# A change to a kernel

A Trainium2 kernel in Tile for eight cores. Each change is traced through the code before it is run; then its result is given, and at the end why.

## The inputs

From the reference program:

~~~python
D_MODEL = 1024
BATCH = 1
SEQ = 1024
DEPTH = 1
DEC_BATCH = 1
DEC_SEQ = 256
PAST_LEN = 128
N_META = 16
ATTN_WIDTH = 512
HYENA_WIDTH = D_MODEL - ATTN_WIDTH
N_HEADS = 4
QK_NOPE = 128
QK_ROPE = 64
V_HEAD = ATTN_WIDTH // N_HEADS
Q_LORA = 256
KV_LORA = 128
ROPE_BASE = 10000.0
Q_BLOCK = 128
HYENA_ORDER = 2
SHORT_CONV = 3
FILTER_EMB = 33
FILTER_BANDS = (FILTER_EMB - 1) // 2
FILTER_HIDDEN = 64
N_FILTERS = HYENA_ORDER * 2 * HYENA_WIDTH
DECAY_TARGET = 1e-2
FAST_DECAY_PCT = 0.3
SLOW_DECAY_PCT = 1.5
D_FF = 4 * D_MODEL
NORM_EPS = 1e-6
IN_COLS = Q_LORA + KV_LORA + QK_ROPE + (HYENA_ORDER + 1) * HYENA_WIDTH
kernel_name = "hymba_mla_hyena_encoder"
~~~

The reference program's inputs, by name, type and shape, before any split over the cores:

~~~text
x_prompt: bfloat16 [1, 1024, 1024]
x_sample: bfloat16 [1, 256, 1024]
meta_tokens: bfloat16 [16, 1024]
pre_mix_g: bfloat16 [1, 1024]
w_in: bfloat16 [1, 1024, 1984]
q_norm_g: bfloat16 [1, 256]
w_uq: bfloat16 [1, 256, 768]
kv_norm_g: bfloat16 [1, 128]
w_ukv: bfloat16 [1, 128, 1024]
conv_w: bfloat16 [1, 3, 1536]
f_w1: bfloat16 [1, 33, 64]
f_b1: bfloat16 [1, 64]
f_freq: bfloat16 [1, 64]
f_w2: bfloat16 [1, 64, 64]
f_b2: bfloat16 [1, 64]
f_w3: bfloat16 [1, 64, 2048]
f_decay: bfloat16 [1, 2048]
hy_bias: bfloat16 [1, 2, 512]
attn_out_g: bfloat16 [1, 512]
hy_out_g: bfloat16 [1, 512]
w_o: bfloat16 [1, 1024, 1024]
post_mix_g: bfloat16 [1, 1024]
pre_mlp_g: bfloat16 [1, 1024]
w_ff1: bfloat16 [1, 1024, 4096]
w_ff2: bfloat16 [1, 4096, 1024]
post_mlp_g: bfloat16 [1, 1024]
~~~

## The kernel

This version passes the check below. Parts that the changes do not touch are left out, as marked.

~~~python
import numpy as np
from concourse import mybir
import concourse.bass as bass
from concourse.replica_groups import get_cc_xor_peer_info
F32, BF, F16 = mybir.dt.float32, mybir.dt.bfloat16, mybir.dt.float16
ACT = mybir.ActivationFunctionType
OP = mybir.AluOpType
AX = mybir.AxisListType
GROUP = [list(range(8))]
EPS = 1e-6
LP, LS = 1040, 272
TP, NTP, TS, NTS = 106, 5, 72, 2
WP, WS = TP * NTP, TS * NTS
HC = WP // 2
CU = WP + 2 + WS + 2
SOFF = WP + 2
SB_ = 1045
SIZES = {
    'wu': (3072, 0, 6),
    'hjs': (1024, 8, 8),
    'hjp': (1024, 8, 8),
    'xo1': (2048, 0, 0),
# ... lines 23 to 100 left out
    'kss': (512, 2, 7),
    'PT': (8192, 2, 7),
    'PTm': (1024, 2, 7),
    'sm': (160, 2, 7),
    'mxm': (16, 2, 7),
    'smeta': (256, 2, 7),
    'Pt0': (4160, 2, 7),
    'Pt1': (2080, 0, -1),
    'cx': (1024, 2, 7),
    'oS': (2560, 0, -1),
    'qas': (256, 2, 7),
    'qrs': (256, 2, 7),
    'Ps': (544, 2, 7),
    'PTs': (768, 2, 7),
    'cxs': (256, 2, 7),
    'sqo': (1280, 0, -1),
    'ro': (640, 2, 7),
    'mx': (2560, 2, 9),
# ... lines 119 to 140 left out
    'hbA': (1024, 9, 9),
    'hbB': (1024, 9, 9),
    'hbS': (512, 9, 9),
    'zgA': (2048, 11, 12),
    'zgB': (2048, 11, 12),
    'zgS': (1024, 11, 12),
    'oA': (1024, 11, 12),
    'oB': (1024, 11, 12),
    'oSm': (512, 11, 12),
    'gA': (8192, 10, 12),
    'gB': (8192, 10, 12),
    'gS': (4096, 10, 12),
    'dgc': (2304, 1, 6),
    'hid': (10240, 10, 11),
}
INSIDE = {'wqr': ('PT', 0), 'wukT': ('PT', 2048), 'qn': ('PT', 3072), 'qt': ('PT', 4352), 'Pt1': ('Pt0', 2080), 'oS': ('Pt0', 0), 'sqo': ('Pt0', 2560)}
def _plan():
    placed, offs = [], {}
    for nm, (n, a, b) in sorted(SIZES.items(), key=lambda kv: (-(kv[1][2] - kv[1][1] >= 6), -kv[1][0])):
        if nm in INSIDE:
            continue
        n = (n + 31) // 32 * 32
        cands = sorted([0] + [o + m for o, m, _, _ in placed])
        for o in cands:
            if all(o + n <= o2 or o2 + m2 <= o or b < a2 or b2 < a for o2, m2, a2, b2 in placed):
                break
        placed.append((o, n, a, b))
        offs[nm] = o
    for nm, (host, o) in INSIDE.items():
        offs[nm] = offs[host] + o
    return offs
def input_shard_spec():
    every = ("core_a", "core_b", "hbm")
    return {"x_prompt": (None, every, None), "x_sample": (None, every, None), "hy_bias": (None, None, every)}
def _dft(L, T, nt, rows):
    W, H = T * nt, L // 2
# ... lines 177 to 188 left out
    for m in (ci, si):
        m[H:] = 0
    out = np.zeros((6, rows, nt, W), np.float16)
    for q, m in enumerate((ce, se, co, so, ci, si)):
        out[q, :T] = m.reshape(nt, T, W).transpose(1, 0, 2)
    return out
def _feats(L, pos):
    t = np.clip(pos, 0, None) / (L - 1.0)
    w = 2.0 * np.pi * pos / L
    f = np.linspace(1e-4, 15, 16)[:, None]
    return np.concatenate([t[None], np.cos(f * w[None]), -np.sin(f * w[None])], 0)
def _tables():
# ... lines 201 to 205 left out
    for L, T, nt, o in ((LP, TP, NTP, 0), (LS, TS, NTS, 5)):
# ... lines 207 to 212 left out
    e64 = np.eye(64)
    fold = np.block([[e64, e64], [e64, -e64]])
    dup = np.block([[e64, e64], [e64, e64]])
    mats = np.concatenate([eye, -eye, fold, dup], 1).astype(np.float16)
    inv = 1.0 / (10000.0 ** (np.arange(0, 64, 2) / 64.0))
    rope = np.zeros((8, 128, 176), np.float32)
    for r in range(8):
        pos = np.concatenate([16 + 128 * r + np.arange(128), 16 + 32 * r + np.arange(32), np.arange(16)])
        ang = pos[None, :] * inv[:, None]
        c, s = np.cos(ang), np.sin(ang)
        rope[r] = np.concatenate([c, c, -s, s], 0)
    q = np.arange(128)
    pats = np.concatenate([(q[:, None] % m == q[None, :] % m) for m in (64, 32)], 1).astype(np.float32)
    return feats, tv, mats, rope, pats
ORDER = (
    "ks k0 hs hp u1 la wt u0 at ta u2 k1 mi u2 la la la hp la la u2 u2 u2 la u0 hp u0 u2 u0 at ta ta ta "
    "ta u1 hs hs hp hp ta at ta ta ta ta ta u0 ks at ta at at ta ta k0 k0 hp hp at hp ta ks ks ks ks hs "
    "ks hs hp hs hp hp hs hs u0 hs hp hp at at at h3 h0 h0 hs hs h0 h0 h0 hs hs h1 wt h2 k1 hs at at hs "
    "hs h1 at at at h1 h1 u1 h2 h2 h2 u1 k1 hp hp h2 hp h1 h3 h3 hp hp h3 h3 u1 hp at hp hp at u1 wt wt "
    "wt hs at hs hs hs at w3 at w3 mi mi mi "
).split()
def _span(a):
    (ps, pn), rest = a.ap[0], a.ap[1:]
    p0, f0 = divmod(a.offset, ps) if ps else (0, a.offset)
    lo = f0 + sum(min(0, st * (n - 1)) for st, n in rest)
    hi = f0 + sum(max(0, st * (n - 1)) for st, n in rest) + 1
    return p0, p0 + pn, lo, hi
class _Model:
    def __init__(self):
        self.clk = {"pe": 0.0, "act": 0.0, "dve": 0.0, "pool": 0.0}
        self.writes, self.reads, self.avail, self.slots = {}, {}, {}, {}
        self.last = 0.0
        self.owner = {}
    def slot(self, kind, n, name):
        self.owner[name] = {}
        q = self.slots.setdefault(kind, [])
        if len(q) >= n:
            self.avail[name] = self.released(q[-n])
        q.append(name)
    def released(self, name):
        return max([r[4] for r in self.reads.get(name, [])] + [w[4] for w in self.writes.get(name, [])] + [0.0])
    def free(self, kind, n):
        q = self.slots.get(kind, [])
        return self.released(q[-n]) if len(q) >= n else 0.0
    def land(self, a, t):
        self.writes.setdefault(a.name, []).append((*_span(a), t, "dma"))
    def psum_owner(self, eng, ins, t):
        for a in ins:
            if a.name in self.owner:
                for who, e in self.owner[a.name].items():
                    if who != eng:
                        t = max(t, e + 0.13)
        return t
    def run(self, eng, outs, ins, cost):
        t = self.clk[eng]
        for group, tables in ((ins, (self.writes,)), (outs, (self.writes, self.reads))):
            for a in group:
                p0, p1, lo, hi = _span(a)
                t = max(t, self.avail.get(a.name, 0.0))
                for table in tables:
                    for q0, q1, l2, h2, e, who in table.get(a.name, ()):
                        if q0 < p1 and p0 < q1 and l2 < hi and lo < h2:
                            t = max(t, e + (0.0 if who == eng == "pe" else 0.12 if who == eng else 0.15))
        if eng != "pe":
# ... lines 277 to 284 left out
        for a in outs:
            sp = _span(a)
            inside = lambda r: sp[0] <= r[0] and r[1] <= sp[1] and sp[2] <= r[2] and r[3] <= sp[3]
            for table in (self.writes, self.reads):
                table[a.name] = [r for r in table.get(a.name, ()) if not inside(r)]
            self.writes[a.name].append((*sp, end, eng))
        if eng != "pe":
            self.last = max(self.last, end)
        return end
class _Engine:
    MODELLED = {"matmul", "activation", "copy", "mul", "tensor_copy", "tensor_tensor", "tensor_scalar", "scalar_tensor_tensor", "tensor_reduce", "reciprocal", "memset"}
    def __init__(self, real, name, model):
        self.real, self.nm, self.model = real, name, model
    def __getattr__(self, op):
# ... lines 299 to 301 left out
        def call(*args, **kw):
            aps = [a for a in args if isinstance(a, bass.AP)]
            outs, ins = aps[:1], aps[1:]
            for k_, a in kw.items():
                if isinstance(a, bass.AP):
                    (outs if k_ in ("out", "accum_out") else ins).append(a)
# ... lines 308 to 315 left out
            elif self.nm == "act":
                cost = (0.05 if op in ("copy", "mul") else 0.16) + 0.00083 * cols + (0.09 if len(outs) > 1 else 0)
            else:
                wide = any(a.dtype == F32 for a in outs + ins if a.ap[1:] and int(np.prod([n for st, n in a.ap[1:]])) > 1)
                cost = (0.06 if cols > 4 else 0.12) + cols * (0.00105 if wide else 0.00053)
                if self.nm == "pool":
                    cost = 0.1 + cols * (0.0014 if op != "tensor_scalar" else 0.0037)
            self.model.run(self.nm, outs, ins, cost)
            return f(*args, **kw)
        return call
def kernel(tc, ins, outs):
    nc = tc.nc
    feats_np, tv_np, mats_np, rope_np, pats_np = _tables()
    d_dp = nc.inline_tensor(_dft(LP, TP, NTP, 112), name="dft_p")
    d_ds = nc.inline_tensor(np.ascontiguousarray(_dft(LS, TS, NTS, 80).transpose(1, 0, 2, 3)), name="dft_s")
    d_feats = nc.inline_tensor(feats_np, name="feats_c")
    d_tv = nc.inline_tensor(tv_np, name="tv_c")
    d_mats = nc.inline_tensor(mats_np, name="mats_c")
    d_rope = nc.inline_tensor(rope_np, name="rope_c")
    d_pats = nc.inline_tensor(pats_np, name="pats_c")
    sync = nc.sync
    model = _Model()
    act, dve, pool, pe = (_Engine(e, n_, model) for e, n_ in ((nc.scalar, "act"), (nc.vector, "dve"), (nc.gpsimd, "pool"), (nc.tensor, "pe")))
    def mm(out, lhsT, rhs, start=True, stop=True, skip=False):
        return pe.matmul(out, lhsT, rhs, start=start, stop=stop, skip_group_check=skip)
    from contextlib import ExitStack
    es = ExitStack()
    with es:
# ... lines 344 to 349 left out
        rl = es.enter_context(tc.sbuf_pool(name="rl", bufs=3))
        ps1 = es.enter_context(tc.psum_pool(name="ps1", bufs=4))
        ps2 = es.enter_context(tc.psum_pool(name="ps2", bufs=2))
        big = es.enter_context(tc.sbuf_pool(name="big", bufs=1))
        offs = _plan()
        made = {}
        def TL(shape, dt, name, first=True):
            if name in made:
                return made[name]
            n = (2 if dt != F32 else 4) * int(np.prod(shape[1:]))
            assert n <= SIZES[name][0], (name, n)
            made[name] = big.tile(shape, dt, name=name, tag=name, offset=offs[name])
            return made[name]
        pending = {}
        def bank():
            q = model.slots.get("b", [])
            if len(q) >= 4 and q[-4] in pending:
                pending[q[-4]]()
            t = ps1.tile([128, 512], F32, name="bk", tag="bk")
            model.slot("b", 4, t[:].name)
            return t
        def dbl():
            t = ps2.tile([128, 2, 512], F32, name="db", tag="db")
            model.slot("d", 2, t[:].name)
            return t
        SYNC_DEP = mybir.DependencyInfo(mybir.DependencyClass.Sync, mybir.DependencyReason.DATA)
        chain = []
        def after(inst, other):
            tc.add_manual_dep(inst.ins, other.ins.name, SYNC_DEP, reason="load order")
        def bulk(out, in_, gate=None):
            i_ = sync.dma_start(out=out, in_=in_)
            if len(chain) >= 3:
                after(i_, chain[-3])
            if gate is not None:
                after(i_, gate)
            chain.append(i_)
            return i_
        mats = cst.tile([128, 512], F16, name="mats")
        I16, NI16, FM, DUP = (mats[:, 128 * i:128 * (i + 1)] for i in range(4))
        ones = cst.tile([128, 512], BF, name="ones")
        dve.memset(ones[:], 1.0)
        epsT = cst.tile([128, 1], F32, name="epsT")
# ... lines 392 to 397 left out
        vecB = TL([11, 128], BF, name="vecB")
        vecC = TL([32, 128], BF, name="vecC")
        tv = TL([128, 21], F32, name="tv")
        ft = TL([33, 2, WP + WS], F16, name="ft")
# ... lines 402 to 408 left out
        vrow = {}
        def rows(q, tile_, base, lst):
            rowi = 0
            for nm, n in lst:
                q.dma_start(out=tile_[rowi:rowi + n, :], in_=ins[nm][0].rearrange("(k p) -> k p", p=128))
                vrow[nm] = base + rowi
                rowi += n
        sync.dma_start(out=xo1[:], in_=ins["x_prompt"][0, :, :])
        act.dma_start(out=mats[:], in_=d_mats[:, :])
        rows(act, vecA, 0, (("pre_mix_g", 8),))
        dve.memset(fw2[:], 0.0)
        sync.dma_start(out=xo2[0:32, :], in_=ins["x_sample"][0, :, :])
        sync.dma_start(out=xo2[32:48, :], in_=ins["meta_tokens"][:, :])
        def load_wc(hf):
            sync.dma_start(out=wc[:, hf:hf + 4, 0:448], in_=ins["w_in"][0, hf * 128:(hf + 4) * 128, 0:448].rearrange("(k p) c -> p k c", p=128))
        load_wc(0)
        pid = sync.partition_id()
        sync.dma_start(out=dcr[:], in_=ins["f_decay"][:, :].rearrange("k (q c) -> k q c", q=4)[:, :, bass.ds(pid * 64, 64)])
        def load_wu(g):
            sync.dma_start(out=wu[:, :, g, :],
                           in_=ins["w_in"][0, :, 448 + 512 * g:448 + 512 * (g + 1)].rearrange("(k p) c -> p k c", p=128)[:, :, bass.ds(pid * 64, 64)])
# ... lines 430 to 434 left out
        vrow["conv"], vrow["hyb"] = 11, 20
        def strips(gate):
            cw = ins["conv_w"][0].rearrange("j (g c) -> j g c", g=3)
            after(sync.dma_start(out=vecB[0:9, 0:64], in_=ins["conv_w"][0].rearrange("j (g c) -> (j g) c", g=3)[:, bass.ds(pid * 64, 64)]), gate)
            for j in range(3):
                sync.dma_start(out=vecB[3 * j:3 * j + 3, 64:128], in_=cw[2 - j, :, bass.ds(pid * 64, 64)])
            sync.dma_start(out=vecB[9:11, :].rearrange("o (r c) -> o r c", r=2), in_=ins["hy_bias"][0].unsqueeze(1).to_broadcast([2, 2, 64]))
            load_wu(0)
            for hf in (0, 64):
                sync.dma_start(out=fw3[hf:hf + 64, :, :],
                               in_=ins["f_w3"][0].rearrange("k (q c) -> k q c", q=4)[:, :, bass.ds(pid * 64, 64)])
            load_wu(1)
            sync.dma_start(out=rope[:], in_=d_rope[bass.ds(pid, 1), :, :].rearrange("a p c -> (a p) c"))
        def pool_loads():
            for i, nm in enumerate(("f_b1", "f_freq", "f_b2")):
                pool.dma_start(out=vecF[i:i + 1, :].rearrange("p (r c) -> p r c", r=2), in_=ins[nm][:, :].unsqueeze(1).to_broadcast([1, 2, 64]))
            pool.dma_start(out=ft[:], in_=d_feats[:, :, :])
        vrow["q_norm_g"], vrow["kv_norm_g"] = 8, 10
        vt = cst.tile([128, 64], F32, name="vt")
        vtF = cst.tile([128, 4], F32, name="vtF")
        def flip(dst, src, n):
            b_ = bank()
            mm(b_[:, 0:n], src[:, :], I16[0:n, 0:n])
            dve.tensor_copy(dst, b_[:, 0:n])
        def V(nm, i=0, n=1):
            return vt[:, vrow[nm] + i:vrow[nm] + i + n]
        def warm(n):
            b_ = bank()
            for _ in range(n):
                mm(b_[:, :], ones[:, 0:128], ones[:, :])
        def colnorm(dst, sq_parts, n, dim):
            b_ = bank()
            for i, sp in enumerate(sq_parts):
                mm(b_[:, 0:n], ones[:, 0:128], sp, start=i == 0, stop=i == len(sq_parts) - 1)
            ms = rot_ln.tile([128, 176], F32, name="lg")
            act.activation(ms[:, 0:n], b_[:, 0:n], ACT.Ln, scale=1.0 / dim, bias=epsT[:, 0:1])
            act.activation(dst, ms[:, 0:n], ACT.Exp, scale=-0.5)
        def rstd(dst, src, P, dim):
            ms = rot.tile([128, 1], F32, name="ms")
            act.activation(ms[0:P, :], src, ACT.Ln, scale=1.0 / dim, bias=epsT[0:P, 0:1])
            act.activation(dst, ms[0:P, :], ACT.Exp, scale=-0.5)
        def adv(gen, n=1):
            for _ in range(n):
                if next(gen, gen) is gen:
                    return False
            return True
        streams, names = [], {}
        flags = {}
        def busy(eng, d):
            pass
        kinds = {}
        def named(nm, gen):
            names[id(gen)] = nm
            return gen
        def uses(kind, gen):
            kinds[id(gen)] = kind
            return gen
        def run_streams():
            for o in ORDER:
                if o[0] == "w" and o[1:].isdigit():
                    warm(int(o[1:]))
                    continue
                g_ = next(g_ for g_ in streams if names[id(g_)] == o)
                next(g_, None)
            for g_ in list(streams):
                assert next(g_, None) is None, names[id(g_)]
        TABLES = "natural_log_exp_and_others"
        act.preload_act_table_set(TABLES)
        scr = cst.tile([128, 8, 8], BF, name="scr")
# ... lines 504 to 512 left out
        CF = WP + WS
        MAGIC = 12582912.0
        fpar = cst.tile([128, 3], F32, name="fpar")
# ... lines 516 to 524 left out
        def xnorm(xt, P):
            junk = rot.tile([128, 1024], BF, name="junk")
            ss = rot.tile([128, 1], F32, name="ss")
            act.activation(junk[0:P, :], xt[0:P, :], ACT.Square, accum_out=ss[0:P, :])
            rs = rot.tile([128, 1], F32, name="rs")
            rstd(rs[0:P, :], ss[0:P, :], P, 1024)
            return rs
        def xscale(xt, P, c0, rs):
            dg = rot.tile([128, 128], F16, name="dg")
            dve.tensor_scalar(dg[0:P, 0:P], I16[0:P, 0:P], rs[0:P, :], None, OP.mult)
            for kk in range(2):
                b = bank()
                for k in range(4):
                    mm(b[:, k * P:(k + 1) * P], xt[0:P, (kk * 4 + k) * 128:(kk * 4 + k + 1) * 128], dg[0:P, 0:P])
                i_ = dve.tensor_tensor(aown[:, kk * 4:kk * 4 + 4, c0:c0 + P], b[:, 0:4 * P].rearrange("p (k t) -> p k t", k=4),
                                       V("pre_mix_g", kk * 4, 4).unsqueeze(2).to_broadcast([128, 4, P]), OP.mult)
            return i_
# ... lines 542 to 552 left out
        def decay(dst, T, o, i):
            for ab in range(2):
                bias = tv[0:T, 14 + o + i:15 + o + i] if ab else 0.0
                act.activation(dst[:, i, ab, :], adc[0:T, :], ACT.Exp, scale=tv[0:T, 7 * ab + o + i:7 * ab + o + i + 1], bias=bias)
# ... lines 557 to 567 left out
        def wrap_in(pieces, bias):
            for pt, lo, n in pieces:
                act.activation(fy[:, lo:lo + n], pt, ACT.Identity, scale=fpar[:, 0:1], bias=bias)
        def wrap():
            dve.tensor_scalar(fr[:], fy[:], MAGIC, MAGIC, OP.add, OP.subtract)
            dve.tensor_tensor(fy[:], fy[:], fr[:], OP.subtract)
# ... lines 574 to 606 left out
        act.preload_act_table_set(TABLES)
        model.clk["act"] += 1.28
        sq1 = TL([128, 2, 160], BF, name="sq1")
        act.activation(sq1[:].rearrange("p m t -> p (m t)"), cq[:, 0:320], ACT.Square)
        cc.wait_inc(cc.sems[0], n1, acquire=[aTp])
        cc.wait_inc(cc.sems[1], n2, acquire=[aTs])
        model.land(aTp, 13.0)
        model.land(aTs, 14.6)
        rq = TL([128, 160], F32, name="rq")
        rk = TL([128, 176], F32, name="rk")
# ... lines 617 to 620 left out
        pats = cst.tile([128, 256], F32, name="pats")
        def latents():
            yield "at", 14.0
            flip(vt[:, 8:11], vecK, 3)
            flip(vt[:, 11:22], vecB, 11)
            colnorm(rk[:], [sq2[:]], 176, 128)
            for q in (2, 5, 8):
                dve.tensor_scalar(dgc[:, q, :], I16, V("conv", q), None, OP.mult)
            flags["dgc2"] = model.last + 0.13
            yield 0.1, ()
            dve.tensor_tensor(kvo[:, 1, :], ck[:, 176:352], rope[:], OP.mult)
            k_done = dve.scalar_tensor_tensor(kvo[:, 0, :], ck[:, 0:176], V("kv_norm_g"), rk[:], OP.mult, OP.mult)
            n3 = cc.remote_dma_broadcast_einops(kva[:], kvo[:, :, 0:160], remote_sem=cc.sems[2], repeat="R p a t -> S p R a t")
            loads(k_done)
            model.last = 0.0
            for i in (1, 2):
                decay(dcP, TP, 0, i)
                flags["decP%d" % i] = model.last + 0.13
            yield 0.1, ()
            colnorm(rq[:], [sq1[:, 0, :], sq1[:, 1, :]], 160, 256)
            for m in range(2):
                dve.scalar_tensor_tensor(cqn[:, m, :], cq[:, m * 160:(m + 1) * 160], V("q_norm_g", m), rq[:], OP.mult, OP.mult)
            for q in (0, 3, 6, 1, 4, 7):
                pool.tensor_scalar(dgc[:, q, :], I16, V("conv", q), None, OP.mult)
            for o_ in range(2):
                pool.tensor_scalar(dgb[:, o_, :], I16, V("hyb", o_), None, OP.mult)
            flags["dgc0"] = flags["dgc1"] = model.clk["pool"] + 0.13
            flags["cqn"] = model.clk["dve"] + 0.13
            model.last = 0.0
            for i in (3, 4):
                decay(dcP, TP, 0, i)
                flags["decP%d" % i] = model.last + 0.13
            yield 0.0, ()
            rows(pool, vecC, 22, (("attn_out_g", 4), ("hy_out_g", 4), ("post_mix_g", 8), ("pre_mlp_g", 8), ("post_mlp_g", 8)))
            pool.dma_start(out=pats[:], in_=d_pats[:, :])
            for i in range(2):
                decay(dcS, TS, 5, i)
            yield 0.0, (), "decS"
            yield "at", 19.0
            cc.wait_inc(cc.sems[2], n3, acquire=[kva[:]])
            model.land(kva[:], 19.0)
            ec.close()
            e2x.append(es.enter_context(ExitStack()))
            e2x.append(e2x[0].enter_context(cs))
            yield 0.0, (), "E1"
        e2x = []
        dp = TL([112, 6, NTP, WP], F16, name="dp")
        dsm = TL([80, 6, NTS, WS], F16, name="dsm")
        wq = TL([128, 2, 768], BF, name="wq")
        wkv = TL([128, 1024], BF, name="wkv")
        wo = TL([128, 8, 1024], BF, name="wo")
        for q in (0, 2):
            bulk(dp[:, q], d_dp[q])
        def loads(gate):
            bulk(wq[:], ins["w_uq"][0].rearrange("(k p) c -> p k c", p=128), gate=gate)
            bulk(wkv[:], ins["w_ukv"][0])
            for q in (1, 3):
                bulk(dp[:, q], d_dp[q])
            t_ = 18.5
            for tl_, d_ in ((dp[:, 0], 1.8), (dp[:, 2], 1.8), (wq[:], 3.0), (wkv[:], 0.8), (dp[:, 1], 1.8), (dp[:, 3], 1.8), (dsm[:], 0.9), (dp[:, 4], 1.8), (dp[:, 5], 1.8)):
                t_ += d_
                model.land(tl_, t_)
            bulk(dsm[:], d_ds[:, :, :, :])
            for q in (4, 5):
                bulk(dp[:, q], d_dp[q])
            for k in range(0, 8, 2):
                bulk(wo[:, k:k + 2, :], ins["w_o"][0, k * 128:(k + 2) * 128, :].rearrange("(k p) c -> p k c", p=128))
        w1 = [None] * 8
        def load_w1(k, gate=None):
            w1[k] = TL([128, 8, 512], BF, name="w1_%d" % k)
            for hf in (0, 4):
                bulk(w1[k][:, hf:hf + 4, :], ins["w_ff1"][0, hf * 128:(hf + 4) * 128, 512 * k:512 * (k + 1)].rearrange("(k p) c -> p k c", p=128), gate=gate)
        xA, xB = TL([128, 512], BF, name="xA"), TL([128, 512], BF, name="xB")
        xS = TL([128, 256], BF, name="xS")
        gmP, glP = TL([128, 512], BF, name="gmP"), TL([128, 512], BF, name="glP")
        gmS, glS = TL([128, 256], BF, name="gmS"), TL([128, 256], BF, name="glS")
        def late_rows():
            for j in range(2):
                for tl, nm in ((gmP, "post_mix_g"), (glP, "post_mlp_g")):
                    sync.dma_start(out=tl[64 * j:64 * (j + 1), :], in_=ins[nm][:, 512 * j:512 * (j + 1)].to_broadcast([64, 512]))
                for tl, r0 in ((xA, 0), (xB, 64)):
                    sync.dma_start(out=tl[64 * j:64 * (j + 1), :], in_=ins["x_prompt"][0, r0:r0 + 64, 512 * j:512 * (j + 1)])
            for j in range(4):
                for tl, nm in ((gmS, "post_mix_g"), (glS, "post_mlp_g")):
                    sync.dma_start(out=tl[32 * j:32 * (j + 1), :], in_=ins[nm][:, 256 * j:256 * (j + 1)].to_broadcast([32, 256]))
                sync.dma_start(out=xS[32 * j:32 * (j + 1), :], in_=ins["x_sample"][0, :, 256 * j:256 * (j + 1)])
        KP = TL([128, 2, 2, WP], F32, name="KP")
        KS = TL([128, 2, 2, WS], F32, name="KS")
        cbs = {}
        def taps(nm, dcs, T, nt, off, do, L, key):
            tap = TL([T, 2, nt, 256], F16, name=nm)
            for i in range(nt):
                if nt == 2 and i == 0:
                    yield "need", "decS"
                if nt > 2 and i > 0:
                    yield "need", "decP%d" % i
                pair = bank(), bank()
# ... lines 718 to 720 left out
                for ab in range(2):
                    dve.tensor_tensor(tap[:, ab, i, :], pair[ab][0:T, 0:256], dcs[:, i, ab], OP.mult)
                model.last = 0.0
                yield 0.2, ()
            eng = dve if nt > 2 else pool
            tq = tap[:].rearrange("p ab i (o d c) -> p ab i o d c", o=2, d=2)
            for o_ in range(2):
# ... lines 728 to 730 left out
            for ab in range(2):
                f_, g_ = tq[:, ab, :, :, 0, :], tq[:, ab, :, :, 1, :]
                eng.tensor_tensor(sd[:, 0, ab], f_, g_, OP.add)
                eng.tensor_tensor(sd[:, 1, ab], f_, g_, OP.subtract)
            fl = lambda a: a.rearrange("p i o c -> p (i o c)")
            for ty in range(2):
                eng.tensor_tensor(fl(cb[:, 2 * ty]), fl(sd[:, ty, 0]), fl(sd[:, ty, 1]), OP.add if ty == 0 else OP.subtract)
                eng.tensor_tensor(fl(cb[:, 2 * ty + 1]), fl(sd[:, ty, 0]), fl(sd[:, ty, 1]), OP.subtract if ty == 0 else OP.add)
            cbs[L] = cb
            yield 0.0, (("dve", 3.0),) if nt > 2 else (("pool", 4.0),), key
        def get(nch):
            return dbl()[:] if nch == 2 else bank()[:].unsqueeze(1)
        def spectra(o_, T, nt, W, D, K, L):
            yield "need", "cb%d" % L
            cb = cbs[L]
            nch = 2 if W > 512 else 1
            cw_ = W // nch
            for ri in range(2):
                t = get(nch)
                for c in range(nch):
# ... lines 751 to 759 left out
        def queries():
# ... lines 761 to 794 left out
            for c in range(2):
                b = bank()
                mm(b[:, 0:320], DUP, qt[:, 2 * c:2 * c + 2, :])
                act.copy(qr[:, 2 * c:2 * c + 2, :].rearrange("p h t -> p (h t)"), b[:, 0:320])
            yield 0.4, (("act", 1.0),), "q"
        U = TL([128, 3, CU], F16, name="U")
        Z = TL([128, 3, CU], F16, name="Z")
        pool.memset(Z[:, :, 0:1], 0.0)
        pool.memset(Z[:, :, CU - 1:CU], 0.0)
        def uproj(g):
            t = dbl()
# ... lines 806 to 826 left out
            dve.tensor_copy(Z[:, g, 1:1 + WP].rearrange("p (c w) -> p c w", c=2), t[:, :, 0:265])
            pool.memset(Z[64:128, g, 1:2], 0.0)
            yield 0.85, (("dve", 0.7),), "zp%d" % g
            b = bank()
            for j in range(3):
                mm(b[:, 0:WS], dgc[:, 3 * j + g, :], U[:, g, SOFF + j:SOFF + j + WS], start=j == 0, stop=j == 2)
            dve.tensor_copy(Z[:, g, SOFF + 1:SOFF + 1 + WS], b[:, 0:WS])
            pool.memset(Z[64:128, g, SOFF + 1:SOFF + 2], 0.0)
            yield 0.25, (("dve", 0.3),), "zs%d" % g
        def hyena(T, nt, W, D, K, base, sfx):
            zin = Z[:, 2, base:base + W]
            nch = 2 if W > 512 else 1
            cw_ = W // nch
            cv_ = lambda a: a.rearrange("p (c w) -> p c w", c=nch)
            yield "need", "z%s2" % sfx
            for o_ in range(2):
                gate = Z[:, o_, base:base + W]
                zf = TL([T, nt, 128], BF, name="zf" + sfx)
                t = get(nch)
                for i in range(nt):
                    mm(t[0:T, i // 4, (i % 4) * 128:(i % 4 + 1) * 128], zin[:, T * i:T * (i + 1)], FM)
                flat = lambda a: a[0:T].rearrange("p b w -> p (b w)")[:, 0:nt * 128].rearrange("p (i c) -> p i c", c=128)
                act.copy(zf[:], flat(t))
                yield 0.35 if nch == 2 else 0.15, (("act", 0.7 if nch == 2 else 0.3),)
                yield "need", "K%s%d" % (sfx, o_)
                pr = TL([128, 4, W], BF, name="pr" + sfx)
                if nch == 1:
                    both = bank()
                for ri in range(2):
                    t = get(nch) if nch == 2 else both[:, 256 * ri:256 * ri + 256].unsqueeze(1)
                    for c in range(nch):
                        for i in range(nt):
                            mm(t[0:64, c, 0:cw_], zf[:, i, 64 * ri:64 * ri + 64], D[0:T, ri, i, c * cw_:(c + 1) * cw_], start=i == 0, stop=i == nt - 1)
                            mm(t[64:128, c, 0:cw_], zf[:, i, 64 - 64 * ri:128 - 64 * ri], D[0:T, 2 + ri, i, c * cw_:(c + 1) * cw_], start=i == 0, stop=i == nt - 1)
                    for q, (xi, ki) in enumerate(((0, 0), (0, 1), (1, 1), (1, 0))):
                        if xi == ri:
                            dve.tensor_tensor(cv_(pr[:, q, :]), t[:, 0:nch, 0:cw_], cv_(K[:, o_, ki, :]), OP.mult)
                    busy("dve", 0.7 if nch == 2 else 0.3)
                    yield 1.4 if nch == 2 else 0.16, (("dve", 0.7 if nch == 2 else 0.3),) if ri else ()
                YT = TL([T, 2, nt, 128], BF, name="YT" + sfx)
                for ri in range(2):
                    t = get(nch)
                    for i in range(nt):
                        ov = t[0:T, i // 4, (i % 4) * 128:(i % 4 + 1) * 128]
                        mm(ov, pr[:, (0, 1)[ri], T * i:T * (i + 1)], I16, start=True, stop=False)
                        mm(ov, pr[:, (2, 3)[ri], T * i:T * (i + 1)], NI16 if ri == 0 else I16, start=False, stop=True)
                    (dve.tensor_copy if ri else act.copy)(YT[:, ri], flat(t))
                yield 1.4 if nch == 2 else 0.5, (("act", 1.2 if nch == 2 else 0.6),)
                t = get(nch)
                for c in range(nch):
                    sl = slice(c * cw_, (c + 1) * cw_)
                    for i in range(nt):
                        st, sp = i == 0, i == nt - 1
                        mm(t[0:64, c, 0:cw_], YT[:, 0, i, 0:64], D[0:T, 0, i, sl], start=st, stop=False)
                        mm(t[64:128, c, 0:cw_], YT[:, 0, i, 64:128], D[0:T, 4, i, sl], start=st, stop=False)
                    for i in range(nt):
                        st, sp = i == 0, i == nt - 1
                        mm(t[0:64, c, 0:cw_], YT[:, 1, i, 64:128], D[0:T, 5, i, sl], start=False, stop=sp)
                        mm(t[64:128, c, 0:cw_], YT[:, 1, i, 0:64], D[0:T, 1, i, sl], start=False, stop=sp)
                PQ = TL([128, W], BF, name="PQ" + sfx)
                act.copy(cv_(PQ[:]), t[:, 0:nch, 0:cw_])
                yield 2.8 if nch == 2 else 0.35, (("act", 0.7 if nch == 2 else 0.35),)
                yield "need", "z%s%d" % (sfx, o_)
                t = get(nch)
                for c in range(nch):
                    sl = slice(c * cw_, (c + 1) * cw_)
                    mm(t[:, c, 0:cw_], dgb[:, o_, :], zin[:, sl], start=True, stop=False)
                    mm(t[:, c, 0:cw_], FM, PQ[:, sl], start=False, stop=True)
                zo = TL([128, W], BF, name="zo%d" % o_ + sfx)
                if o_ == 0:
                    dve.tensor_tensor(cv_(zo[:]), t[:, 0:nch, 0:cw_], cv_(gate), OP.mult)
                else:
                    dve.tensor_tensor(cv_(zo[0:64, :]), t[0:64, 0:nch, 0:cw_], cv_(gate[0:64]), OP.mult)
                    dve.tensor_tensor(cv_(zo[64:128, :])[:, ::-1, ::-1], t[64:128, 0:nch, 0:cw_], cv_(gate[64:128]), OP.mult)
                zin = zo[:]
                yield 0.65 if nch == 2 else 0.2, (("dve", 0.8 if nch == 2 else 0.4),)
            P, L = (128, LP) if nch == 2 else (32, LS)
# ... lines 904 to 913 left out
        SCL = 192.0 ** -0.5
        mx = TL([128, 8, 160], F16, name="mx")
        mixb = {}
        def attention():
# ... lines 918 to 920 left out
            kss = TL([128, 256], F16, name="kss")
            pool.tensor_copy(kss[:].rearrange("p (r t) -> p r t", r=8), kva[:, :, 0, 128:160])
            bm = bank()
            for h in range(4):
# ... lines 925 to 931 left out
            PT = TL([128, 8, 4, 128], F16, name="PT")
            PTm = TL([16, 4, 128], F16, name="PTm")
            def keys(j0):
                b = bank()
                for j in range(j0, min(10, j0 + 4)):
                    src = kva[:, j, 0, 0:128] if j < 8 else kss[:, (j - 8) * 128:(j - 7) * 128]
                    mm(b[:, (j - j0) * 128:(j - j0 + 1) * 128], src, I16)
                n = min(10, j0 + 4) - j0
                if j0 == 8:
                    mm(b[0:16, 256:384], kvo[:, 0, 160:176], I16)
                (act.copy if j0 != 4 else dve.tensor_copy)(kvK[:, j0:j0 + n, :].rearrange("p j c -> p (j c)"), b[:, 0:n * 128])
                if j0 == 8:
                    act.copy(kvM[:], b[0:16, 256:384])
            Pts, sc_, dgs = {}, {}, {}
            def scores(h):
                sc_[h] = []
                for c in range(2):
                    b = bank()
                    mm(b[:], qa[:, h, 0:128], kva[:, 4 * c:4 * c + 4, 0, 0:128], start=True, stop=False)
                    mm(b[:], qr[:, h, 0:128], kva[:, 4 * c:4 * c + 4, 1, 0:128], start=False, stop=True)
                    dve.tensor_reduce(sm[:, h, c:c + 1], b[:], AX.X, OP.max)
                    sc_[h].append(b)
                    pending[b[:].name] = lambda: exps(h)
                dve.tensor_scalar(sm[:, h, 0:1], sm[:, h, 0:1], sm[:, h, 1:2], mxm[:, h:h + 1], OP.max, OP.max)
                dve.tensor_scalar(sm[:, h, 1:2], sm[:, h, 0:1], -SCL, None, OP.mult)
            def exps(h):
                if h in Pts:
                    return
                for b in sc_[h]:
                    pending.pop(b[:].name)
                Pt = TL([128, 1040], F16, name="Pt%d" % (h % 2))
                for c in range(2):
                    act.activation(Pt[:, 512 * c:512 * (c + 1)], sc_[h][c][:], ACT.Exp, scale=SCL, bias=sm[:, h, 1:2], accum_out=sm[:, h, 2 + c:3 + c])
                act.activation(Pt[:, 1024:1040], smeta[:, h, :], ACT.Exp, scale=SCL, bias=sm[:, h, 1:2], accum_out=sm[:, h, 4:5])
                Pts[h] = Pt
            def norms(h):
                dve.tensor_scalar(sm[:, h, 2:3], sm[:, h, 2:3], sm[:, h, 3:4], sm[:, h, 4:5], OP.add, OP.add)
                dve.reciprocal(sm[:, h, 5:6], sm[:, h, 2:3])
                dgs[h] = rl.tile([128, 128], F16, name="dga")
                dve.tensor_scalar(dgs[h][:], I16, sm[:, h, 5:6], None, OP.mult)
            def trans(h):
                Pt = Pts[h]
                dg = dgs[h]
                for c in range(2):
                    b = bank()
                    for j in range(4):
                        mm(b[:, j * 128:(j + 1) * 128], Pt[:, (4 * c + j) * 128:(4 * c + j + 1) * 128], dg[:])
                    (act.copy if c else dve.tensor_copy)(PT[:, 4 * c:4 * c + 4, h, :], b[:].rearrange("p (j q) -> p j q", j=4))
                b = bank()
                mm(b[0:16, 0:128], Pt[:, 1024:1040], dg[:])
                dve.tensor_copy(PTm[:, h, :], b[0:16, 0:128])
            def head(h):
                yield "need", ("att" if h < 2 else "tr%d" % (h - 2))
                scores(h)
                yield 1.05, ()
                exps(h)
                busy("dve", 1.3)
                yield 1.05, (("act", 1.7),), "sc%d" % h
                norms(h)
                yield 0.0, ()
                trans(h)
                busy("act", 0.6)
                yield 0.65, (("dve", 1.0),), "tr%d" % h
# ... lines 995 to 1025 left out
            dg = rot.tile([128, 128], F16, name="dga")
# ... lines 1027 to 1057 left out
                dve.scalar_tensor_tensor(mx[:, h, :], oS[:, h, :], V("attn_out_g", h), ro[:], OP.mult, OP.mult)
            yield 0.4, (("act", 0.6), ("dve", 1.2)), "mx"
        def mixhalf():
            yield "need", "mx"
            for nm, P, c0, n in GR:
                mixb[nm] = bank()
                for k in range(4):
                    for j in range(128 // P):
                        mm(mixb[nm][P * j:P * (j + 1), 0:n], mx[:, k, c0:c0 + P], wo[:, k, j * n:(j + 1) * n], start=k == 0, stop=False)
                yield 1.0, ()
        GR = (("A", 64, 0, 512), ("B", 64, 64, 512), ("S", 32, 128, 256))
        args_p = (TP, NTP, WP, dp, KP, LP)
        args_s = (TS, NTS, WS, dsm, KS, LS)
        def att_all():
            yield "need", "cqn"
            yield "at", 22.5
            yield from queries()
            yield "need", "E1"
            flip(vt[:, 22:54], vecC, 32)
            yield from attention()
        def weights():
            for key in ("zs0", "zs1", "zs2", "cb%d" % LS):
                yield "need", key
            load_w1(0)
            load_w1(1)
            late_rows()
            for k in (2, 3, 4):
                load_w1(k)
            yield 0.0, ()
        cs = tc.collective(replica_groups=GROUP, shared_outs=[hrcs["p"][:], hrcs["s"][:]], sems=2)
        sends = {}
        def send(sfx):
            e2 = e2x[1]
            sends[sfx] = e2.remote_dma_broadcast_einops(hrcs[sfx][:], hsds[sfx][:], remote_sem=e2.sems[0 if sfx == "p" else 1],
                                                        rearrange="R p S c -> S p R c")
        def hyp():
            yield "need", "cqn"
            yield "at", 21.0
            yield from hyena(TP, NTP, WP, dp, KP, 1, "p")
            send("p")
            yield 0.0, ()
        def hys():
            yield from hyena(TS, NTS, WS, dsm, KS, SOFF + 1, "s")
            yield "need", "hsdp"
            send("s")
            yield 0.0, ()
        def then(*gens):
            for g_ in gens:
                yield from g_
        def guarded(key, gen):
            yield "need", key
            yield from gen
        def at(t, gen):
            yield "at", t
            yield from gen
# ... lines 1113 to 1117 left out
            named("ta", at(15.0, uses("bb", then(taps("tapP", dcP, TP, NTP, 0, 0, LP, "cb%d" % LP), taps("tapS", dcS, TS, NTS, WP, 5, LS, "cb%d" % LS))))),
# ... lines 1119 to 1134 left out
        for P, sfx in ((128, "p"), (32, "s")):
            junk = TL([128, 8, 64], BF, name="hj" + sfx)
            st = rot.tile([128, 2], F32, name="hst")
# ... lines 1138 to 1141 left out
        w2 = [TL([128, 4, 1024], BF, name="w2_%d" % k) for k in range(8)]
# ... lines 1143 to 1145 left out
        def late_rows_norm(P, c0, hrc, st):
            rstd(st[0:P, 1:2], st[0:P, 0:1], P, 512)
            dg = rot.tile([128, 128], F16, name="hdg")
            dve.tensor_scalar(dg[0:P, 0:P], I16[0:P, 0:P], st[0:P, 1:2], None, OP.mult)
            return dg
        def late_cols(P, c0, hrc, dg):
            t = bank()
            for j in range(4):
                mm(t[:, j * P:(j + 1) * P], hrc[:, 2 * j:2 * j + 2, :].rearrange("p r c -> p (r c)"), dg[0:P, 0:P])
            dve.tensor_tensor(mx[:, 4:8, c0:c0 + P], t[:, 0:4 * P].rearrange("p (j t) -> p j t", j=4),
                              V("hy_out_g", 0, 4).unsqueeze(2).to_broadcast([128, 4, P]), OP.mult)
        LATE = ((128, 0, hrcs["p"]), (32, 128, hrcs["s"]))
# ... lines 1158 to 1160 left out
        def pat(nm):
            return pats[:, 128:256] if nm == "S" else pats[:, 0:128]
        def square(src, n):
            jk = rl.tile([128, 512], BF, name="jk")
            s_ = rl.tile([128, 1], F32, name="ssq")
            act.activation(jk[:, 0:n], src, ACT.Square, accum_out=s_[:])
            return s_
        def total(s_, nm):
            t_ = dbl()
            mm(t_[:, 0, 0:1], pat(nm), s_[:])
            return t_[:, 0, 0:1]
        def proj(w, src, ks, P, c0, n, out, k0, k1):
            for k in ks:
                for j in range(128 // P):
                    mm(out[P * j:P * (j + 1), 0:n], src[:, k, c0:c0 + P], w(k)[:, j * n:(j + 1) * n], start=k == k0, stop=k == k1)
        f_in = TL([128, 8, 160], BF, name="f_in")
        hres, yg, ssq, rs_, hbf = {}, {}, {}, {}, {}
        def mix_proj(nm, P, c0, n):
            proj(lambda k: wo[:, k, :], mx, range(4, 8), P, c0, n, mixb[nm], 0, 7)
            ssq[nm] = square(mixb[nm][:, 0:n], n)
            yg[nm] = TL([128, n], F32, name="yg" + nm)
            dve.tensor_tensor(yg[nm][:], mixb[nm][:, 0:n], (gmS if nm == "S" else gmP)[:], OP.mult)
        def mix_norm(nm, P, c0, n):
            tt = total(ssq[nm], nm)
            rs_[nm] = rl.tile([128, 1], F32, name="rs1")
            rstd(rs_[nm][:], tt, 128, 1024)
            hbf[nm] = TL([128, n], BF, name="hb" + nm)
            dve.scalar_tensor_tensor(hbf[nm][:], yg[nm][:], rs_[nm][:, 0:1], xg[nm][:], OP.mult, OP.add)
        def mix_cols(nm, P, c0, n):
            nt = n // 128
            t = dbl()
            b = t[:, 0, :]
            for c in range(nt):
                mm(b[:, c * 128:(c + 1) * 128], hbf[nm][:, c * 128:(c + 1) * 128], I16)
            J = 128 // P
            fv = f_in[:, :, c0:c0 + P].rearrange("p (j c) t -> p c j t", j=J)
            gv = V("pre_mlp_g", 0, 8).rearrange("p (j c) -> p c j", j=J)
            bv = b[:, 0:nt * 128].rearrange("p (c j t) -> p c j t", c=nt, j=J)
            for c in range(nt):
                dve.tensor_tensor(fv[:, c], bv[:, c], gv[:, c].unsqueeze(2).to_broadcast([128, J, P]), OP.mult)
# ... lines 1201 to 1216 left out
        def stats(nm, n):
# ... lines 1218 to 1223 left out
            l_ = cst.tile([128, 3], F32, name="lq" + nm)
# ... lines 1225 to 1231 left out
        for step, lo in enumerate(range(0, 32, 3)):
# ... lines 1233 to 1237 left out
            r_ = rl.tile([128, 480], BF, name="r_")
# ... lines 1239 to 1247 left out
        def ff2(nm, P, c0, n):
            ys[nm] = bank()
            proj(w2v, hid, range(16), P, c0, n, ys[nm], 0, 31)
            yield
            proj(w2v, hid, range(16, 32), P, c0, n, ys[nm], 0, 31)
            ssq[nm] = square(ys[nm][:, 0:n], n)
            zgs[nm] = TL([128, n], F32, name="zg" + nm)
            dve.scalar_tensor_tensor(zgs[nm][:], ys[nm][:, 0:n], qv[nm], (glS if nm == "S" else glP)[:], OP.mult, OP.mult)
            yield
        def emit(cc, gi, nm, P, c0, n):
            tt = total(ssq[nm], nm)
            ms = rl.tile([128, 1], F32, name="ms3")
            act.activation(ms[:], tt, ACT.Ln, scale=aq[nm], bias=epsT[:, 0:1])
            rs = rl.tile([128, 1], F32, name="rs3")
# ... lines 1262 to 1272 left out
        def store(nm, P, c0, n):
            for j in range(128 // P):
                if nm == "S":
                    dst = outs[1][0].rearrange("(r t) (j c) -> j t r c", r=8, j=4)[j]
                else:
                    dst = outs[0][0].rearrange("(r ab t) (j c) -> ab j t r c", r=8, ab=2, j=2)[0 if nm == "A" else 1, j]
                (act if j % 2 and nm == "S" else sync).dma_start(out=dst, in_=gat[nm][P * j:P * (j + 1), :, :])
# ... lines 1280 to 1292 left out
~~~

## The check

Each version is built for the chip and then run in the instruction-level simulator with its race detector on. The run must end, and the outputs must be finite and agree with the reference within bounds. A version can fail by a data race, a semaphore race, a deadlock, NaN or inf, wrong values, a read of memory that it has not written, or a refusal by the build. The simulator fills memory that was never written with NaN and refuses most reads of bytes that still belong to an earlier tile. Tile gives a tile its slot at its first write; tiles of one tag take their slots in the order in which the code first writes them, while other ready work may be reordered; a deadlock over slots is found when the kernel is built.

## Change 1, to the kernel above

~~~diff
--- before.py
+++ after.py
@@ -153,7 +153,7 @@
     'dgc': (2304, 1, 6),
     'hid': (10240, 10, 11),
 }
-INSIDE = {'wqr': ('PT', 0), 'wukT': ('PT', 2048), 'qn': ('PT', 3072), 'qt': ('PT', 4352), 'Pt1': ('Pt0', 2080), 'oS': ('Pt0', 0), 'sqo': ('Pt0', 2560)}
+INSIDE = {'wqr': ('PT', 0), 'wukT': ('PT', 2048), 'qn': ('PT', 3072), 'qt': ('PT', 4352), 'Pt1': ('Pt0', 2080), 'oS': ('wq', 0), 'sqo': ('Pt0', 2560)}
 def _plan():
     placed, offs = [], {}
     for nm, (n, a, b) in sorted(SIZES.items(), key=lambda kv: (-(kv[1][2] - kv[1][1] >= 6), -kv[1][0])):
@@ -225,11 +225,11 @@
     pats = np.concatenate([(q[:, None] % m == q[None, :] % m) for m in (64, 32)], 1).astype(np.float32)
     return feats, tv, mats, rope, pats
 ORDER = (
-    "ks k0 hs hp u1 la wt u0 at ta u2 k1 mi u2 la la la hp la la u2 u2 u2 la u0 hp u0 u2 u0 at ta ta ta "
-    "ta u1 hs hs hp hp ta at ta ta ta ta ta u0 ks at ta at at ta ta k0 k0 hp hp at hp ta ks ks ks ks hs "
-    "ks hs hp hs hp hp hs hs u0 hs hp hp at at at h3 h0 h0 hs hs h0 h0 h0 hs hs h1 wt h2 k1 hs at at hs "
-    "hs h1 at at at h1 h1 u1 h2 h2 h2 u1 k1 hp hp h2 hp h1 h3 h3 hp hp h3 h3 u1 hp at hp hp at u1 wt wt "
-    "wt hs at hs hs hs at w3 at w3 mi mi mi "
+    "ks at la ta u0 u2 hs u1 hp k0 k1 mi wt u2 ta ta u0 la u2 u2 u1 la ta ta u2 ta la la la la at at hp "
+    "hp ta hp u2 ta ta ta ta ta at ks hp u0 u0 u0 u1 u1 k1 u0 at u1 hs ta k0 k0 at at hp ta hp u1 k1 hs "
+    "ta at at at h3 h0 h2 h0 h1 hp h0 hp h0 h0 ks hp hp ks ks ks ks at hs hs h1 hp hs hp wt wt wt wt hp "
+    "h1 h1 hs at at at hs hs hp h1 h3 hs hs h2 h3 hp h3 h2 hs hs at w2 hp h2 h2 hs hs hs h3 hs hp hp at "
+    "hp hs hs hs hp at at at w4 at w4 mi mi mi "
 ).split()
 def _span(a):
     (ps, pn), rest = a.ap[0], a.ap[1:]
@@ -362,9 +362,6 @@
             return made[name]
         pending = {}
         def bank():
-            q = model.slots.get("b", [])
-            if len(q) >= 4 and q[-4] in pending:
-                pending[q[-4]]()
             t = ps1.tile([128, 512], F32, name="bk", tag="bk")
             model.slot("b", 4, t[:].name)
             return t
@@ -651,8 +648,6 @@
                 decay(dcP, TP, 0, i)
                 flags["decP%d" % i] = model.last + 0.13
             yield 0.0, ()
-            rows(pool, vecC, 22, (("attn_out_g", 4), ("hy_out_g", 4), ("post_mix_g", 8), ("pre_mlp_g", 8), ("post_mlp_g", 8)))
-            pool.dma_start(out=pats[:], in_=d_pats[:, :])
             for i in range(2):
                 decay(dcS, TS, 5, i)
             yield 0.0, (), "decS"
@@ -672,7 +667,7 @@
         for q in (0, 2):
             bulk(dp[:, q], d_dp[q])
         def loads(gate):
-            bulk(wq[:], ins["w_uq"][0].rearrange("(k p) c -> p k c", p=128), gate=gate)
+            bulk(wq[:], ins["w_uq"][0].rearrange("(k p) c -> p k c", p=128))
             bulk(wkv[:], ins["w_ukv"][0])
             for q in (1, 3):
                 bulk(dp[:, q], d_dp[q])
@@ -680,11 +675,13 @@
             for tl_, d_ in ((dp[:, 0], 1.8), (dp[:, 2], 1.8), (wq[:], 3.0), (wkv[:], 0.8), (dp[:, 1], 1.8), (dp[:, 3], 1.8), (dsm[:], 0.9), (dp[:, 4], 1.8), (dp[:, 5], 1.8)):
                 t_ += d_
                 model.land(tl_, t_)
-            bulk(dsm[:], d_ds[:, :, :, :])
+            bulk(dsm[:], d_ds[:, :, :, :], gate=gate)
             for q in (4, 5):
                 bulk(dp[:, q], d_dp[q])
             for k in range(0, 8, 2):
                 bulk(wo[:, k:k + 2, :], ins["w_o"][0, k * 128:(k + 2) * 128, :].rearrange("(k p) c -> p k c", p=128))
+            rows(sync, vecC, 22, (("attn_out_g", 4), ("hy_out_g", 4), ("post_mix_g", 8), ("pre_mlp_g", 8), ("post_mlp_g", 8)))
+            sync.dma_start(out=pats[:], in_=d_pats[:, :])
         w1 = [None] * 8
         def load_w1(k, gate=None):
             w1[k] = TL([128, 8, 512], BF, name="w1_%d" % k)
@@ -853,13 +850,19 @@
                 if nch == 1:
                     both = bank()
                 for ri in range(2):
-                    t = get(nch) if nch == 2 else both[:, 256 * ri:256 * ri + 256].unsqueeze(1)
-                    for c in range(nch):
-                        for i in range(nt):
-                            mm(t[0:64, c, 0:cw_], zf[:, i, 64 * ri:64 * ri + 64], D[0:T, ri, i, c * cw_:(c + 1) * cw_], start=i == 0, stop=i == nt - 1)
-                            mm(t[64:128, c, 0:cw_], zf[:, i, 64 - 64 * ri:128 - 64 * ri], D[0:T, 2 + ri, i, c * cw_:(c + 1) * cw_], start=i == 0, stop=i == nt - 1)
+                    part = lambda r: both[:, 256 * r:256 * r + 256].unsqueeze(1)
+                    if nch == 2:
+                        ts_ = {ri: get(nch)}
+                    else:
+                        ts_ = {0: part(0), 1: part(1)} if ri == 0 else {}
+                    for r, t in ts_.items():
+                        for c in range(nch):
+                            for i in range(nt):
+                                mm(t[0:64, c, 0:cw_], zf[:, i, 64 * r:64 * r + 64], D[0:T, r, i, c * cw_:(c + 1) * cw_], start=i == 0, stop=i == nt - 1)
+                                mm(t[64:128, c, 0:cw_], zf[:, i, 64 - 64 * r:128 - 64 * r], D[0:T, 2 + r, i, c * cw_:(c + 1) * cw_], start=i == 0, stop=i == nt - 1)
                     for q, (xi, ki) in enumerate(((0, 0), (0, 1), (1, 1), (1, 0))):
                         if xi == ri:
+                            t = ts_[ri] if nch == 2 else part(ri)
                             dve.tensor_tensor(cv_(pr[:, q, :]), t[:, 0:nch, 0:cw_], cv_(K[:, o_, ki, :]), OP.mult)
                     busy("dve", 0.7 if nch == 2 else 0.3)
                     yield 1.4 if nch == 2 else 0.16, (("dve", 0.7 if nch == 2 else 0.3),) if ri else ()
~~~

### Trace

1. The hunks, in order.
 - `INSIDE`: `oS` (2560 bytes) moves from `('Pt0', 0)` to `('wq', 0)`.
 - `ORDER`: a new interleaving of the streams; no other index changes.
 - `bank()`: the forced call `pending[q[-4]]()` goes. Tag `bk`, 4 PSUM slots.
 - `latents`: the `vecC` rows and the `pats` load leave the Pool queue.
 - `loads`: `wq` loses `gate=gate`, `dsm` gains it, and the `vecC` rows and `pats` are issued on `sync` at the end.
 - `hyena`: for `nch == 1` both halves of bank `both` are filled at `ri == 0`.

2. `oS` placement. `_plan` places every name not in `INSIDE` first, so `offs['wq']` exists by the time `offs[host] + o` is formed. `wq` is `[128, 2, 768]` BF, 3072 bytes, and `TL` asserts that its `SIZES` entry holds that. 2560 fits. `att_all` runs `yield from queries()` to its end before `attention()`, and `queries`, going by its name and place, is the consumer of `wq`; its body is partly left out. The first write of `oS` then waits for the release of the `wq` tile, whose accessors were traced earlier. Inside `Pt0`, `sqo` at 2560..3840 still overlaps `Pt1` at 2080..4160, as before.

3. Could a third tile share the bytes of `wq` while `oS` lives? That turns on the phase interval of `wq` in `SIZES`, in lines 23 to 100, which are left out. It matters most for the `w1_*` loads, now traced earlier. The printed lines show no conflict; the point stays an open risk.

4. `ORDER`, step counts. Each stream must be exhausted at the end, or `assert next(g_, None) is None` trips. Counts in the new string: `la` 7, `ta` 15, `at` 20, `hp` 21, `hs` 20, `ks` 7, `k0` and `k1` 3 each, `u0`, `u1`, `u2` 6 each, each head 5, `wt` 5, `mi` 4. The old string gives the same counts.

5. `ORDER`, producers before consumers; `need` is only a yield here, so trace order decides.
 - Taps: `ta2` does i=0. `la3` makes `decP1` and `decP2`; `ta4` (i=1) and `ta6` (i=2) follow it. `la4` makes 3 and 4; `ta8` and `ta10` follow. `la5` makes `decS`; `ta13` follows.
 - `cbs[LP]` is set in `ta11`, before step 2 of `k0` and `k1`. `cbs[LS]` is set in `ta15`. `ks` has 7 steps for two 3-step spectra, so one leading step; its first read is `ks3`, after `ta15`.
 - `hp4` (first `zf`) follows `u2` step 5. `hp6` follows all of `k0`, `hp14` all of `k1`. `hs4` follows `ks7`.
 - The loads of `w1_0` to `w1_4` are in `wt5`, after `u0`, `u1` and `u2` step 6 and after `ta15`, which are exactly the four needs of `weights`.
 No Python `KeyError` and no read ahead of its writer follows from the printed lines.

6. Heads. Scores, exps, norms and transposes run as: h0 complete; h1 scores, exps, norms, trans; h3 scores; h2 scores; h3 exps, norms; h2 exps, norms, trans; h3 trans. `Pt1` is shared by h1 and h3, and h3 exps follows h1 trans. `Pt0` is shared by h0 and h2, and h2 exps follows h0 trans. `dga` in `rl` has 3 slots, taken by h0, h1, h3, h2; the fourth reuses h0's, whose trans is traced. Attention step `at16` follows every transpose, as in the old string, and steps 11 to 15 follow h0's only or more. The step bodies are partly left out, but no transpose they could have relied on has moved behind them.

7. The removed guard: can a bank be requested while score banks still await `exps`? For h1: 2 score banks, then `hs6` (`YT`, 2 banks), `hp` uses `dbl`, and `wt` none. That is 4, so nothing is reused. For h3: score banks b0, b1; `hs10` takes b2 for `zf`; `hs11` is a bare need; h2 scores take b3 and then b4, which needs one of the four slots to come free. `exps(3)` is traced after h2's scores. So b4's first matmul waits for the first of these slots to come free, that of b2 after its `zf` copy; the ACT reads of b0 and b1 stand later in trace order.

8. Is that wait a cycle? `exps(3)` needs h3's two score banks, the `sm` columns written by VectorE from those banks, and `Pt1` free after h1's transposes, all traced before b4. None needs b4 or any later bank. ScalarE work between h3's scores and its exps is the `zf` copy from b2, whose slot is earlier than b4's. Slots of one tag go in first-write order, and b0 to b3 all precede b4. The matmul therefore waits on ScalarE, which waits on nothing behind it. The old call shifted trace order; its removal leaves the release dependency in place, so neither a deadlock nor an overwrite follows. In `exps`, `pending.pop` still finds both entries.

9. `mixb` holds 3 of the 4 banks, but the three `mi` steps that take them remain last, after the final `at` and `w4`. `warm(4)` takes one bank with no reader. Closed.

10. Sends. New tail: `hp20`, then `hs18`, `hs19`, `hs20` (`send("s")`), then `hp21` (`send("p")`). The order of the two sends is swapped. They use different remote semaphores, `e2.sems[1]` and `e2.sems[0]`, and different buffers, and every core runs the same order. `hs20` still follows `hp20`, which its need `hsdp` names. No wait can be met by the other's increments.

11. Loads. `rows(sync, vecC, 22, ...)` runs in `la3`; `vecC` is created earlier, and `flip(vt[:, 22:54], vecC, 32)` comes after `E1`. `vrow` is set earlier than before. Cast question: a transfer on the SP queue must not cast, since the Trainium skill's DMA page ties casting to GpSimd. `late_rows` already loads `post_mix_g` and `post_mlp_g` by `sync` into BF tiles, so those rows are bf16, and the weights go the same way; the other three gains come from the same input set. `pats` is F32 on both sides.

12. Of the edges that `bulk` can add, `wq` without the gate depends only on the load chain; its tile's bytes count as well. `dsm` waits for `k_done`, traced just before `loads(k_done)`; that instruction waits on none of the later loads. The flip of `vecC` behind the `wo` loads creates only delay.

13. `hyena`, `nch == 1`, `nt = 2`, W = 144. At `ri = 0`, r=0 writes columns 0..143 of `both`, partitions 0..63 and 64..127, i = 0, 1; then r=1 writes columns 256..399. The Trainium skill's PSUM page says a `first_mm` matmul clears the written-bits of the whole bank in its quadrants, not the data. Both r=0 groups have ended when r=1 starts, so their sums stand. The two half-partition groups interleave but lie in different quadrants. VectorE then reads `part(0)`, and at `ri = 1`, with `ts_ = {}`, `part(1)`, already written. For `nch == 2`, `ts_[ri]` is the fresh double bank, as before. Values are unchanged.

14. Weighing. No step reached a failure. The riskiest new access is the write of `oS` over `wq`; the line that orders it is `yield from queries()` ahead of `yield from attention()`, with the unseen interval of `wq` against the earlier `w1` loads as the residue, which would show as a slot deadlock. The removed guard is closed by step 8. The forecast is a pass.

Verdict before the run: it passes the check (chance of passing: 73 in 100).

### Result

The version passed the check.

## Why change 1 passed

A near version deadlocked:

~~~text
concourse.bass_interp.DeadlockException: Deadlock detected!
Tile oS_1443 (needed by I-1449, InstTensorCopy from kernel.py::324) is waiting for a slot of tag 'oS' (without tag= or offset=, a tile's tag is its name) of pool 'big' (bufs=1); live tiles on the bytes of that tag's free slots: Pt0_984.
Tile gA_1726 (needed by I-1890, InstMemset from kernel.py::324) is waiting for a slot of tag 'gA' (without tag= or offset=, a tile's tag is its name) of pool 'big' (bufs=1); live tiles on the bytes of that tag's free slots: wo_345.
[cut]
~~~

From that version to this one:

~~~diff
--- before.py
+++ after.py
@@ -154,5 +154,5 @@
     'hid': (10240, 10, 11),
 }
-INSIDE = {'wqr': ('PT', 0), 'wukT': ('PT', 2048), 'qn': ('PT', 3072), 'qt': ('PT', 4352), 'Pt1': ('Pt0', 2080), 'oS': ('Pt0', 0), 'sqo': ('Pt0', 2560)}
+INSIDE = {'wqr': ('PT', 0), 'wukT': ('PT', 2048), 'qn': ('PT', 3072), 'qt': ('PT', 4352), 'Pt1': ('Pt0', 2080), 'oS': ('wq', 0), 'sqo': ('Pt0', 2560)}
 def _plan():
     placed, offs = [], {}
@@ -226,9 +226,9 @@
     return feats, tv, mats, rope, pats
 ORDER = (
-    "ks u2 wt k0 la at ta mi u1 k1 u0 hs hp u2 ta u0 u2 u2 la la ta u1 u2 u2 ta ta ta ta la ta ta la la "
-    "u1 ta ks ta hp hp at at la hp hs at hs u1 hp ta u1 k0 k0 at ta hp at at hp ta ta u0 k1 u0 u0 u0 u1 "
-    "hp at at at h3 h1 h0 h0 ks k1 ks ks ks h0 hp h0 ks hs h0 hs hp h2 hp at h1 hp hp hs wt wt wt wt hp "
-    "h1 h1 hs hs hs at hp hs hs at h1 h3 hp hs h3 hs at h3 at hp hs h3 hs hp hp at at hp hs hp hs at hs "
-    "at hs hs h2 at h2 w4 mi mi mi h2 h2 "
+    "ks at la ta u0 u2 hs u1 hp k0 k1 mi wt u2 ta ta u0 la u2 u2 u1 la ta ta u2 ta la la la la at at hp "
+    "hp ta hp u2 ta ta ta ta ta at ks hp u0 u0 u0 u1 u1 k1 u0 at u1 hs ta k0 k0 at at hp ta hp u1 k1 hs "
+    "ta at at at h3 h0 h2 h0 h1 hp h0 hp h0 h0 ks hp hp ks ks ks ks at hs hs h1 hp hs hp wt wt wt wt hp "
+    "h1 h1 hs at at at hs hs hp h1 h3 hs hs h2 h3 hp h3 h2 hs hs at w2 hp h2 h2 hs hs hs h3 hs hp hp at "
+    "hp hs hs hs hp at at at w4 at w4 mi mi mi "
 ).split()
 def _span(a):
@@ -668,5 +668,5 @@
             bulk(dp[:, q], d_dp[q])
         def loads(gate):
-            bulk(wq[:], ins["w_uq"][0].rearrange("(k p) c -> p k c", p=128), gate=gate)
+            bulk(wq[:], ins["w_uq"][0].rearrange("(k p) c -> p k c", p=128))
             bulk(wkv[:], ins["w_ukv"][0])
             for q in (1, 3):
@@ -676,5 +676,5 @@
                 t_ += d_
                 model.land(tl_, t_)
-            bulk(dsm[:], d_ds[:, :, :, :])
+            bulk(dsm[:], d_ds[:, :, :, :], gate=gate)
             for q in (4, 5):
                 bulk(dp[:, q], d_dp[q])
~~~

Why it holds: the easiest break was the new interleaving around the score tiles and `oS`. Here the last `h2` and `h3` steps, `trans(2)` and `trans(3)`, stand before the sixteenth `at`, and `'oS': ('wq', 0)` puts `oS` on bytes whose consumer, taken from its name and place to be `queries()`, is exhausted by `yield from queries()` before `yield from attention()`. So the write of `oS` waits only for work already traced.

The near version kept `'oS': ('Pt0', 0)` and ended its `ORDER` with `at hs hs h2 at h2 w4 mi mi mi h2 h2`. All 20 `at` steps, the write of `oS` among them, then precede `norms(2)` and `trans(2)`, which reads `Pt0`. The message shows `oS_1443` waiting on live `Pt0_984`. The deciding rule is Tile's: a tile is released only after all its accessors, and tiles of one tag are first written in code order. The cycle, read from the printed lines: `oS` waits for `trans(2)`; its `bk` banks come after the three of `mixb`, whose matmuls read `mx`, and `mx` is computed from `oS`. `gA` waiting on `wo_345` is likely a consequence. Four hunks changed together (`INSIDE`, `ORDER`, and the gates of `wq` and `dsm`), of which the first two touch this cycle; which alone suffices was not run.

On a chip. No chip run of this version is shown, and a pass in the simulator leaves that open.

The trace in hindsight. The forecast was right. Steps 2 and 6 decided it: `oS` leaves `Pt0`, and every transpose precedes at16. The step 3 doubt, the interval of `wq` in `SIZES`, is settled by the pass, as is step 11's dtype doubt over three gains. Step 12's "depends only on the load chain" rests on left-out lines: the printed `bulk` calls leave two entries in `chain` before `wq`, and an edge needs three. Step 2 also leans on the partly left-out `queries`, and step 6 on the unseen step bodies of `attention`. Steps 7 and 8 close the removed guard soundly: b4 waits for the `zf` copy from b2, which is traced before it and needs no later bank.

To carry over. When a reordering moves trace steps and a tile shares another tile's bytes, check that every access of the old tile is traced before the new tile's first write, and that none needs a pool slot queued behind consumers of the new tile.
